# A change to a kernel

A Trainium2 kernel in Tile. Each change is traced through the code before it is run; then its result is given, and at the end why.

## The inputs

From the reference program:

~~~python
D_MODEL = 2048
BATCH = 1
SEQ = 256
DEPTH = 1
CHUNK = 64
QUERY_BLOCK = 128
SB_HEADS = 8
SB_HEAD_DIM = 128
MLA_HEADS = 8
MLA_NOPE_DIM = 128
MLA_ROPE_DIM = 64
MLA_V_DIM = 128
MLA_Q_RANK = 768
MLA_KV_RANK = 512
N_BRANCHES = 2
D_FF = -(-8 * D_MODEL // (3 * 256)) * 256
ROPE_THETA = 10000.0
NORM_EPS = 1e-6
NEG_INF = -1e30
SB_WIDTH = SB_HEADS * SB_HEAD_DIM
MLA_QK_DIM = MLA_NOPE_DIM + MLA_ROPE_DIM
IN_WIDTHS = [SB_WIDTH, SB_WIDTH, SB_WIDTH, MLA_Q_RANK, MLA_KV_RANK, MLA_ROPE_DIM, N_BRANCHES * D_MODEL]
D_IN = int(sum(IN_WIDTHS))
IN_OFFSETS = [int(o) for o in np.cumsum(IN_WIDTHS)[:-1]]
kernel_name = "sandwich_gated_stickbreaking_mla_swiglu"
_drawn_inputs = setup_inputs
def setup_inputs(seed: int = 0) -> dict:
    key = jax.random.key(seed)
    ks = jax.random.split(key, 20)
    f32 = jnp.float32
    def w(k, shape, fan_in):
        return jax.random.normal(k, shape, f32) * fan_in ** -0.5
    def gain(k, dim):
        return 1.0 + 0.1 * jax.random.normal(k, (DEPTH, dim), f32)
    x = jax.random.normal(ks[0], (BATCH, SEQ, D_MODEL), f32)
    offsets = jax.random.randint(ks[1], (BATCH, 1), 0, 4096) * CHUNK
    positions = (offsets + jnp.arange(SEQ, dtype=jnp.int32)[None, :]).astype(jnp.int32)
    return {
        "x": x,
        "positions": positions,
        "norm_pre_mix": gain(ks[2], D_MODEL),
        "w_in": w(ks[3], (DEPTH, D_MODEL, D_IN), D_MODEL),
        "b_gate": 0.1 * jax.random.normal(ks[4], (DEPTH, N_BRANCHES * D_MODEL), f32),
        "q_norm": gain(ks[5], MLA_Q_RANK),
        "w_uq": w(ks[6], (DEPTH, MLA_Q_RANK, MLA_HEADS * MLA_QK_DIM), MLA_Q_RANK),
        "kv_norm": gain(ks[7], MLA_KV_RANK),
        "w_ukv": w(ks[8], (DEPTH, MLA_KV_RANK, MLA_HEADS * (MLA_NOPE_DIM + MLA_V_DIM)), MLA_KV_RANK),
        "w_o_sb": w(ks[9], (DEPTH, SB_WIDTH, D_MODEL), SB_WIDTH),
        "w_o_mla": w(ks[10], (DEPTH, MLA_HEADS * MLA_V_DIM, D_MODEL), MLA_HEADS * MLA_V_DIM),
        "w_out": w(ks[11], (DEPTH, D_MODEL, D_MODEL), D_MODEL),
        "norm_post_mix": gain(ks[12], D_MODEL),
        "norm_pre_ffn": gain(ks[13], D_MODEL),
        "w_gate_up": w(ks[14], (DEPTH, D_MODEL, 2 * D_FF), D_MODEL),
        "w_down": w(ks[15], (DEPTH, D_FF, D_MODEL), D_FF),
        "norm_post_ffn": gain(ks[16], D_MODEL),
    }
def setup_inputs(seed=0):
    import zlib
    import numpy as np
    out = dict(_drawn_inputs(seed))
    spreads = {}
    factors = {'q_norm': 3.112}
    for name, (base, spread) in spreads.items():
        noise = np.random.default_rng([zlib.crc32(name.encode()), seed]).standard_normal(out[name].shape)
        drawn = base * np.exp(spread * noise) if base else spread * noise
        out[name] = __import__('jax').numpy.asarray(drawn.astype(out[name].dtype))
    for name, factor in factors.items():
        out[name] = (out[name] * factor).astype(out[name].dtype)
    return out
~~~

## The kernel

This version passes the check below. Parts that the changes do not touch are left out, as marked.

~~~python
import math
from contextlib import ExitStack
import numpy as np
import concourse.bass as bass
import concourse.tile as tile
from concourse import mybir
from concourse.masks import make_identity
from concourse._compat import with_exitstack
F32 = mybir.dt.float32
F32R = mybir.dt.float32r
I32 = mybir.dt.int32
AF = mybir.ActivationFunctionType
ALU = mybir.AluOpType
AX = mybir.AxisListType
P = 128
D = 2048
T = 256
NH = 8
KD = D // P
FF = 5632
KF = FF // P
EPS = 1e-6
COLS = (("norm_pre_mix", KD), ("q_norm", 6), ("kv_norm", 4), ("b_gate", 32), ("norm_pre_ffn", KD), ("inv_freq", 1))
NEG = -1e30
MAGIC = 1.5 * 2.0 ** 23
LIM = 0.49999997
LATE = 4
TURN = 7
GP = (1,)
HOLD = 1
SB_SCALE = 128 ** -0.5
MLA_SCALE = 192 ** -0.5
TWO_PI = 2.0 * math.pi
INV_2PI_BITS = 0x28BE60DB9391054A7F09D5F47D4D377036D8A5664F10E4107F9458EAF7AEF1586DC91B8E909374B8
INV_2PI_LEN = 320
def inv_two_pi_chunks(n):
    out, pos = [], 2
    for j in range(n):
        chunk = (INV_2PI_BITS >> (INV_2PI_LEN - pos - 12)) & 0xFFF
        out.append(float(chunk) * 2.0 ** -(pos + 12))
        pos += 12
    return out
@with_exitstack
def block_kernel(ctx: ExitStack, tc: tile.TileContext, a: dict, out: bass.AP):
    nc = tc.nc
    V, S, G, TE = nc.vector, nc.scalar, nc.gpsimd, nc.tensor
    const = ctx.enter_context(tc.tile_pool(name="const", bufs=1))
    big = ctx.enter_context(tc.tile_pool(name="big", bufs=1))
    wp = ctx.enter_context(tc.tile_pool(name="wp", bufs=3))
    sl = ctx.enter_context(tc.tile_pool(name="sl", bufs=52))
    tmp = ctx.enter_context(tc.tile_pool(name="tmp", bufs=2))
    pmm = ctx.enter_context(tc.tile_pool(name="pmm", bufs=2, space=bass.MemoryType.PSUM))
    pat = ctx.enter_context(tc.tile_pool(name="pat", bufs=4, space=bass.MemoryType.PSUM))
    def slot(name, dt=F32):
        return sl.tile([P, 2, T], dt, tag="slot", name=name)
    def at_bank(name):
        return pat.tile([P, 512], F32, tag="at", name=name)
    def mm_pair(name):
        return pmm.tile([P, 2, 512], F32, tag="mm", name=name)
    S.preload_act_table_set("sqrt_and_others")
    packed = const.tile([P, sum(n for _, n in COLS)], F32, tag="packed", name="packed")
    nc.sync.dma_start(packed, a["columns"])
    cols, at = {}, 0
    for name, n in COLS:
        cols[name] = packed[:, at:at + n]
        at += n
    gpre = cols["norm_pre_mix"]
    ones = const.tile([P, P], F32, tag="ones", name="ones")
    V.memset(ones, 1.0)
    streams, split_ins = {}, [None, None]
    def unit(stream, cols_n, cuts=1, eng=None, first=None):
        off = streams.get(stream, 0)
        streams[stream] = off + P * cols_n
        src = a[stream][off:off + P * cols_n].rearrange("(p c) -> p c", p=P)
        raw = wp.tile([P, 1024], F32, tag="raw", name=f"raw_{stream}_{off}", bufs=4)
        hi = wp.tile([P, 1024], F32R, tag="hi", name=f"hi_{stream}_{off}", bufs=4)
        lo = wp.tile([P, 1024], F32R, tag="lo", name=f"lo_{stream}_{off}", bufs=4)
        w = cols_n // cuts
        for c in range(cuts):
            cs = slice(c * w, c * w + w)
            if first:
                first(c)
            nc.sync.dma_start(raw[:, cs], src[:, cs])
            split_ins[0] = S.activation(hi[:, cs], raw[:, cs], AF.Copy)
            mi = (eng or V).tensor_tensor(lo[:, cs], raw[:, cs], hi[:, cs].bitcast(F32), op=ALU.subtract)
            if eng is None:
                split_ins[1] = mi
        return hi, lo
    xs = big.tile([P, KD, 2, T], F32R, tag="A", name="xs")
    xT = [None] * 8
    def load_x(k, n):
        if k % 2 == 0:
            xT[k // 2] = slot(f"xT{k // 2}")
        x_t = xT[k // 2]
        i = k % 2
        nc.sync.dma_start(x_t[:, i:i + n], a["xT"][:, k:k + n, :])
        for i in range(i, i + n):
            S.activation(xs[:, k, 0], x_t[:, i], AF.Copy, scale=gpre[:, k:k + 1])
            V.scalar_tensor_tensor(xs[:, k, 1], x_t[:, i], gpre[:, k:k + 1], xs[:, k, 0].bitcast(F32),
                                   op0=ALU.mult, op1=ALU.subtract)
            k += 1
    def rsqrt(r, v):
        t = slot("newton").rearrange("p a b -> p (a b)")[:, :r.free_size()]
        S.activation(r, v, AF.Sqrt)
        V.reciprocal(r, r)
        V.tensor_tensor(t, r, r, op=ALU.mult)
        V.tensor_tensor(t, t, v, op=ALU.mult)
        V.tensor_scalar(t, t, -0.5, 1.5, op0=ALU.mult, op1=ALU.add)
        V.tensor_tensor(r, r, t, op=ALU.mult)
    def row_sums(acc, name):
        ps = at_bank(f"{name}_row")
        TE.matmul(ps[:, :T], lhsT=ones, rhs=acc, start=True, stop=True)
        return ps[:, :T]
    def col_sums(acc, name):
        ps = at_bank(f"{name}_col")
        for t in range(2):
            TE.matmul(ps[:, t:t + 1], lhsT=acc[:, t * P:(t + 1) * P], rhs=ones[:, 0:1], start=t == 0, stop=True,
                      skip_group_check=True)
        return ps[:, 0:2]
    hooks, count = {}, [0]
    def at_unit(u, *fns):
        hooks.setdefault(u, []).extend(fns)
    def unit_done(mm):
        u = count[0]
        count[0] += 1
        with tc.issue_after(mm.ins), tc.issue_after(split_ins[0].ins), tc.issue_after(split_ins[1].ins):
            for fn in hooks.pop(u, ()):
                fn()
    def pair(name, stream, K, per, rhs, first=None, eng=None, middle=None, after=None):
        ps = mm_pair(f"{name}_ps")
        for u in range(K // per):
            cuts = (4 if u == 0 else 2) if first else 1
            with ExitStack() as order:
                if after and u >= after[0]:
                    for ins in after[1:]:
                        order.enter_context(tc.issue_after(ins))
                hi, lo = unit(stream, per * 2 * P, cuts, eng(u) if eng else None, first and (lambda c: first(u, c)))
            for i in range(per):
                k = u * per + i
                if middle and i == per // 2:
                    middle(u)
                for j in range(2):
                    o = (i * 2 + j) * P
                    r = rhs(k)
                    TE.matmul(ps[:, j, :], lhsT=hi[:, o:o + P], rhs=r, start=k == 0, stop=False,
                              skip_group_check=True)
                    mm = TE.matmul(ps[:, j, 0:T], lhsT=lo[:, o:o + P], rhs=r[:, 0], start=False, stop=k == K - 1,
                                   skip_group_check=True)
            unit_done(mm)
        return ps
    def fold(ps, row, out_t):
        tb = tmp.tile([P, 2, T], F32, tag="t2", name="tb", bufs=6)
        S.activation(tb, ps[:, :, T:], AF.Copy)
        V.tensor_tensor(out_t, ps[:, :, 0:T], tb, op=ALU.add)
        if row is not None:
            V.tensor_tensor(out_t, out_t, row[:, None, :].to_broadcast([P, 2, T]), op=ALU.mult)
    def token(name, stream, K, lhs, done=None):
        if done:
            ps = [mm_pair(f"{name}_ps{t}")[:, 0] for t in range(2)]
        else:
            both = mm_pair(f"{name}_ps")
            ps = [both[:, t] for t in range(2)]
        n = K // 2
        late = LATE if done else 0
        order = [(u, t) for u in range(n - late) for t in range(2)]
        order += [(u, t) for t in range(2) for u in range(n - late, n)]
        w = {}
        for u, t in order:
            if u not in w:
                w[u] = unit(stream, 1024)
            hi, lo = w[u]
            ts = slice(t * P, t * P + P)
            for i in range(2):
                k = u * 2 + i
                l = lhs(k)
                cs = slice(i * 512, i * 512 + 512)
                TE.matmul(ps[t], lhsT=l[:, 0, ts], rhs=hi[:, cs], start=k == 0, stop=False)
                TE.matmul(ps[t], lhsT=l[:, 1, ts], rhs=hi[:, cs], start=False, stop=False)
                mm = TE.matmul(ps[t], lhsT=l[:, 0, ts], rhs=lo[:, cs], start=False, stop=k == K - 1)
            if t == 1:
                unit_done(mm)
            if done and u == n - 1:
                done(ps[t], t)
        return ps
    xk = lambda k: xs[:, k]
    def load_first(u, c):
        if u == 0:
            load_x(c, 1)
        else:
            load_x(4 * u + 2 * c, 2)
    r0 = const.tile([P, T], F32, tag="r", name="r0")
    r0c = const.tile([P, 2], F32, tag="r0c", name="r0c")
# ... lines 193 to 195 left out
    r0c_sq = const.tile([P, 2], F32, tag="r0c_sq", name="r0c_sq")
    acc_x = []
    def x_stats():
        ssx = slot("ssx")
        for c in range(8):
            sq = ssx if c == 0 else tmp.tile([P, 2, T], F32, tag="t2", name=f"sq{c}", bufs=6)
            S.activation(sq, xT[c], AF.Square)
            if c:
                G.tensor_tensor(ssx, ssx, sq, op=ALU.add)
            yield
        acc = slot("ssx1")[:, 0]
        G.tensor_tensor(acc, ssx[:, 0], ssx[:, 1], op=ALU.add)
        acc_x.append(acc)
    def x_scale():
        acc = acc_x[0]
        v = slot("vx")[:, 0]
        V.tensor_scalar(v, row_sums(acc, "x"), 1.0 / D, EPS, op0=ALU.mult, op1=ALU.add)
        rsqrt(r0, v)
        vc = const.tile([P, 2], F32, tag="vxc", name="vxc")
        V.tensor_scalar(vc, col_sums(acc, "x"), 1.0 / D, EPS, op0=ALU.mult, op1=ALU.add)
        rsqrt(r0c, vc)
        V.tensor_tensor(r0_sq[:, 0], r0, r0, op=ALU.mult)
        V.tensor_tensor(r0c_sq, r0c, r0c, op=ALU.mult)
        V.tensor_scalar_mul(r0q, r0, SB_SCALE)
    ident = const.tile([P, P], F32, tag="ident", name="ident")
    negones = const.tile([P, P], F32, tag="negones", name="negones")
    negT = const.tile([P, P], F32, tag="negT", name="negT")
    negT_r = const.tile([P, P], F32R, tag="negT_r", name="negT_r")
    negones_r = const.tile([P, P], F32R, tag="negones_r", name="negones_r")
    perm = const.tile([P, P], F32, tag="perm", name="perm")
    mask = const.tile([P, 384], F32, tag="mask", name="mask")
    sgn = const.tile([P, 1], F32, tag="sgn", name="sgn")
# ... lines 228 to 234 left out
        G.affine_select(negT, negones, pattern=[[-1, P]], compare_op=ALU.is_ge, fill=0.0, base=0,
                        channel_multiplier=1)
# ... lines 237 to 249 left out
        V.tensor_tensor(a2, a1, ang, op=ALU.subtract)
        V.tensor_tensor(a1, a1, a2, op=ALU.subtract)
        V.tensor_tensor(a2, ang, a1, op=ALU.subtract)
        def wrap(t):
            V.tensor_scalar(pf, t, MAGIC, -MAGIC, op0=ALU.add, op1=ALU.add)
            V.tensor_tensor(t, t, pf, op=ALU.subtract)
# ... lines 256 to 260 left out
        V.tensor_tensor(turn, turn, pf, op=ALU.subtract)
# ... lines 262 to 276 left out
        S.activation(sint, turn, AF.Sin, scale=TWO_PI)
        S.activation(cost, cost, AF.Sin, scale=TWO_PI)
# ... lines 279 to 287 left out
    lat = {}
    for nm, n in (("q", 6), ("kv", 4)):
        acc = slot(f"acc_{nm}")[:, 0]
        g = cols[f"{nm}_norm"]
        for p in range(n // 2):
            first = nm == "q" and p == 0
            ps = pair(f"lat_{nm}{p}", "w_lat", KD, 4, xk, load_first if first else None)
            s = tmp.tile([P, 2, T], F32, tag="t2", name="s", bufs=6)
            fold(ps, None, s)
            sq = tmp.tile([P, 2, T], F32, tag="t2", name="sq", bufs=6)
# ... lines 298 to 310 left out
        lat[nm] = acc
    def rope_of(raw, name):
        ps = at_bank(f"{name}_sw")
        TE.matmul(ps[:, :T], lhsT=perm, rhs=raw, start=True, stop=True)
        u = tmp.tile([P, 2, T], F32, tag="t2", name="u", bufs=6)
        u1, u2 = u[:, 0], u[:, 1]
        V.tensor_tensor(u1, raw, cost, op=ALU.mult)
        V.tensor_tensor(u2, ps[:, :T], sint, op=ALU.mult)
        return u1, u2
    kps = at_bank("kr_ps")
    for u in range(2):
        hi, lo = unit("w_kr", 1024)
        for i in range(8):
            k = u * 8 + i
            TE.matmul(kps, lhsT=hi[:, i * P:i * P + P], rhs=xs[:, k], start=k == 0, stop=False, skip_group_check=True)
            mm = TE.matmul(kps[:, 0:T], lhsT=lo[:, i * P:i * P + P], rhs=xs[:, k, 0], start=False, stop=k == KD - 1,
                           skip_group_check=True)
        unit_done(mm)
    kraw = slot("kraw")[:, 0]
    def take_k():
        kb = slot("kb")[:, 0]
        S.activation(kb, kps[:, T:], AF.Copy)
        V.tensor_tensor(kraw, kps[:, 0:T], kb, op=ALU.add)
        V.tensor_tensor(kraw, kraw, r0, op=ALU.mult)
    at_unit(count[0] + 1, take_k)
    qsb, ksb, vsb = [], [], []
    def proj_q(p):
        ps = pair(f"q_sb{p}", "w_q", KD, 4, xk)
        t = slot(f"q_sb{p}")
        fold(ps, r0q, t)
        qsb.append(t)
    def proj_k(p):
        ps = pair(f"k_sb{p}", "w_k", KD, 4, xk)
        t = slot(f"k_sb{p}")
        fold(ps, r0, t)
        ksb.append(t)
    def proj_v(c):
        ps = token(f"v_sb{c}", "w_v", KD, xk)
        for t in range(2):
            v = slot(f"v_sb{c}{t}")
            V.tensor_scalar_mul(v.rearrange("p a b -> p (a b)"), ps[t], r0c[:, t:t + 1])
            vsb.append(v)
    def rope_k():
        u1, u2 = rope_of(kraw, "k")
        V.tensor_tensor(krr, u1, u2, op=ALU.add)
    at_unit(26, rope_k)
    rlat = slot("rlat")
    rq, rkv = rlat[:, 0], rlat[:, 1]
    rkvc = const.tile([P, 2], F32, tag="rkvc", name="rkvc")
    def lat_scale(r, sums, acc, r_x, r_x_sq, n, name, scale=None):
        v = slot(f"v_{name}").rearrange("p a b -> p (a b)")[:, :r.free_size()]
        V.scalar_tensor_tensor(v, sums(acc, name), 1.0 / n, r_x_sq, op0=ALU.mult, op1=ALU.mult)
        V.tensor_scalar_add(v, v, EPS)
        rsqrt(r, v)
        V.tensor_tensor(r, r, r_x, op=ALU.mult)
        if scale:
            V.tensor_scalar_mul(r, r, scale)
    at_unit(25, lambda: lat_scale(rq, row_sums, lat["q"], r0, r0_sq[:, 0], 768, "q", MLA_SCALE))
    at_unit(29, lambda: lat_scale(rkv, row_sums, lat["kv"], r0, r0_sq[:, 0], 512, "kv"))
    at_unit(32, lambda: lat_scale(rkvc, col_sums, lat["kv"], r0c, r0c_sq, 512, "kvc"))
    for p in range(4):
        proj_q(p)
    qn, kn, vm, qz = [], [], [], []
    for p in range(4):
        ps = pair(f"qn{p}", "w_uqn", 6, 3, lambda k: lat["q", k])
# ... lines 376 to 378 left out
    for p in range(4):
        z = slot(f"qz{p}")
        G.memset(z[64:128, 0], 0.0)
        G.memset(z[0:64, 1], 0.0)
        qz.append(z)
    def rope_q(p, s):
        for j in range(2):
            u1, u2 = rope_of(s[:, j], f"q{p}{j}")
            z = qz[2 * p + j]
            V.tensor_tensor(z[0:64, 0], u1[0:64], u2[0:64], op=ALU.add)
            V.tensor_tensor(z[64:128, 1], u1[64:128], u2[64:128], op=ALU.add)
    for p in range(2):
        ps = pair(f"qr{p}", "w_uqr", 6, 3, lambda k: lat["q", k])
        s = tmp.tile([P, 2, T], F32, tag="t2", name="s", bufs=6)
        fold(ps, rq, s)
        at_unit(count[0] + 1, lambda p=p, s=s: rope_q(p, s))
    for p in range(4):
        ps = pair(f"kn{p}", "w_ukn", 4, 4, lambda k: lat["kv", k])
        t = slot(f"kn{p}")
        fold(ps, rkv, t)
        kn.append(t)
    for c in range(2):
        ps = token(f"vm{c}", "w_ukv", 4, lambda k: lat["kv", k])
        for t in range(2):
            v = slot(f"vm{c}{t}")
            V.tensor_scalar_mul(v.rearrange("p a b -> p (a b)"), ps[t], rkvc[:, t:t + 1])
            vm.append(v)
    def vpart(v, h, t):
        return v[2 * (h // 4) + t].rearrange("p a b -> p (a b)")[:, (h % 4) * P:(h % 4) * P + P]
    def split_to(t, ps):
        S.activation(t[:, 0], ps, AF.Copy)
        V.tensor_tensor(t[:, 1], ps, t[:, 0].bitcast(F32), op=ALU.subtract)
    ymla, ysb = [None] * NH, [None] * NH
    part = {}
    def mla_scores(h):
        p, j = h // 2, h % 2
        q, k, z = qn[p][:, j], kn[p][:, j], qz[p][:, j]
        s = at_bank(f"s{h}")
        for l, r in ((q, k), (z, krr)):
            TE.matmul(s[:, 0:128], lhsT=l[:, 0:128], rhs=r[:, 0:128], start=r is k, stop=r is krr,
                      skip_group_check=True)
            TE.matmul(s[:, 128:384], lhsT=l[:, 128:256], rhs=r, start=False, stop=r is krr, skip_group_check=True)
        mx = tmp.tile([P, 4], F32, tag="mx", name="mx", bufs=3)
        e = slot(f"e{h}").rearrange("p a b -> p (a b)")[:, 0:384]
# ... lines 423 to 431 left out
    def mla_turn(h):
        e = part[h]
        pt = at_bank(f"pt{h}")
        for i, o in ((0, 0), (1, 128), (2, 256)):
            TE.transpose(pt[:, o:o + 128], e[:, i * 128:i * 128 + 128], ident)
        pT = slot(f"pT{h}").rearrange("p a b -> p (a b)")[:, 0:384]
        S.activation(pT, pt[:, 0:384], AF.Copy)
        part[h] = pT
    def mla_values(h):
        pT = part[h]
        y = at_bank(f"ym{h}")
        TE.matmul(y[:, 0:T], lhsT=vpart(vm, h, 0), rhs=pT[:, 0:256], start=True, stop=False, skip_group_check=True)
        TE.matmul(y[:, 128:T], lhsT=vpart(vm, h, 1), rhs=pT[:, 256:384], start=False, stop=True, skip_group_check=True)
        t = slot(f"ymla{h}", F32R)
        split_to(t, y[:, 0:T])
        ymla[h] = t
    last_exp = [None]
    def flat(t):
        return t.rearrange("p a b -> p (a b)")
    def below_diagonal(x):
        G.affine_select(x, x, pattern=[[0, 2], [1, P]], compare_op=ALU.is_gt, fill=0.0, base=0, channel_multiplier=-1)
# ... lines 453 to 521 left out
    for jj in range(16):
        ps = pair(f"gate{jj}", "w_gate", KD, 4, xk)
        t = slot(f"gate{jj}")
        fold(ps, r0, t)
        gates.append(t)
    xres = []
    for t in range(2):
        for n in range(4):
            x_t = slot(f"x{t}{n}")
            G.dma_start(x_t.rearrange("p a b -> p (a b)"), a["x"][t * P:(t + 1) * P, n * 512:(n + 1) * 512])
            xres.append(x_t)
    gpost = []
    for n in range(4):
        g_t = slot(f"gpost{n}")
        G.dma_start(g_t.rearrange("p a b -> p (a b)"),
                    a["norm_post_mix"][n * 512:(n + 1) * 512].partition_broadcast(P))
        G.tensor_scalar_mul(g_t, g_t, -1.0)
        gpost.append(g_t)
    gffn = []
    for n in range(4):
        g_t = slot(f"gffn{n}")
        G.dma_start(g_t.rearrange("p a b -> p (a b)"),
                    a["norm_pre_ffn"][n * 512:(n + 1) * 512].partition_broadcast(P))
        gffn.append(g_t)
    mixed = []
    for jj in range(16):
        gt = gates[jj]
        with tc.issue_after(last_exp[0].ins):
            for b in range(2):
                S.activation(gt[:, b], gt[:, b], AF.Sigmoid, bias=cols["b_gate"][:, 16 * b + jj:16 * b + jj + 1])
        ps = mm_pair(f"wo{jj}_ps")
        for u in range(2):
            hi, lo = unit("w_o", 1024)
            for i in range(4):
                k = u * 4 + i
                for j in range(2):
                    o = (i * 2 + j) * P
                    r = (ysb, ymla)[j][k]
                    TE.matmul(ps[:, j, :], lhsT=hi[:, o:o + P], rhs=r, start=k == 0, stop=False, skip_group_check=True)
                    mm = TE.matmul(ps[:, j, 0:T], lhsT=lo[:, o:o + P], rhs=r[:, 0], start=False, stop=k == 7,
                                   skip_group_check=True)
            unit_done(mm)
        s = tmp.tile([P, 2, T], F32, tag="t2", name="s", bufs=6)
        fold(ps, None, s)
        V.tensor_tensor(s, s, gt, op=ALU.mult)
        V.tensor_tensor(s[:, 0], s[:, 0], s[:, 1], op=ALU.add)
        m = slot(f"mixed{jj}", F32R)
# ... lines 569 to 571 left out
    ss1 = const.tile([P, 2, 4], F32, tag="ss1", name="ss1")
    ss2 = const.tile([P, 2, 4], F32, tag="ss2", name="ss2")
    mg, hres = {}, {}
    hs = big.tile([P, KD, 2, T], F32R, tag="A", name="hs")
    gf = cols["norm_pre_ffn"]
    def squares(ss, x, t, n):
        sq = tmp.tile([P, 512], F32, tag="t2", name="sqo", bufs=6)
        S.activation(sq, x, AF.Square, accum_out=ss[:, t, n:n + 1])
    ready = [None]
    def neg_rsqrt(ss, t, name, between=None):
        r, v, p, y = [const.tile([P, 1], F32, tag=f"{name}{i}{t}", name=f"{name}{i}{t}") for i in range(4)]
        V.tensor_reduce(p, ss[:, t, 0:3], axis=AX.X, op=ALU.add)
        V.tensor_scalar(p, p, 4.0 / D, 4.0 * EPS, op0=ALU.mult, op1=ALU.add)
        V.tensor_scalar(v, ss[:, t, 3:4], 4.0 / D, p, op0=ALU.mult, op1=ALU.add)
        act = S.activation(y, v, AF.Sqrt)
        if between:
            between()
        V.reciprocal(y, y)
        V.scalar_tensor_tensor(r, y, v, y, op0=ALU.mult, op1=ALU.mult)
        ready[0] = act.ins, V.scalar_tensor_tensor(r, r, 3.0, y, op0=ALU.subtract, op1=ALU.mult).ins
        return r
    def mg_part(ps, t, n):
        mg[t, n] = flat(slot(f"mg{t}{n}"))
        V.tensor_tensor(mg[t, n], ps, flat(gpost[n]), op=ALU.mult)
    r1s = [None, None]
    def after_mix(ps, t):
        squares(ss1, ps, t, 3)
        r1s[t] = neg_rsqrt(ss1, t, "r1", None if t else lambda: mg_part(ps, t, 3))
        if t == 0:
            for n in range(4):
                residual(0, n)
        else:
            tp = first_residual()
            with tc.issue_after(ready[0][1]):
                first_parts(tp)
                mg_part(ps, 1, 3)
                for n in range(1, 4):
                    turned(0, n)
    hgs = {}
    def residual(t, n):
        x_t = flat(xres[t * 4 + n])
        hres[t, n] = x_t
        V.scalar_tensor_tensor(x_t, mg[t, n], r1s[t], x_t, op0=ALU.mult, op1=ALU.add)
        hg = tmp.tile([P, 512], F32, tag="t2", name="hg", bufs=6)
        G.tensor_tensor(hg, x_t, flat(gffn[n]), op=ALU.mult)
        hgs[t, n] = hg
    def turned(t, n):
        ts = slice(t * P, t * P + P)
        tp = at_bank(f"tp{n}{t}")
        for kk in range(4):
            TE.transpose(tp[:, kk * P:kk * P + P], hgs[t, n][:, kk * P:kk * P + P], ident)
        ks = slice(4 * n, 4 * n + 4)
        tp = tp.rearrange("p (k t) -> p k t", t=P)
        S.activation(hs[:, ks, 0, ts], tp, AF.Copy)
        V.tensor_tensor(hs[:, ks, 1, ts], tp, hs[:, ks, 0, ts].bitcast(F32), op=ALU.subtract)
    def first_residual():
        x_t = flat(xres[4])
        hres[1, 0] = x_t
        tp = at_bank("tp01")
        for k in range(4):
            c = slice(k * P, k * P + P)
            h = V.scalar_tensor_tensor(x_t[:, c], mg[1, 0][:, c], r1s[1], x_t[:, c], op0=ALU.mult, op1=ALU.add)
            TE.transpose(tp[:, c], x_t[:, c], ident)
        ready[0] = ready[0][0], h.ins
        return tp
    def first_parts(tp):
        ts = slice(P, 2 * P)
        for k in range(4):
            S.activation(hs[:, k, 0, ts], tp[:, k * P:k * P + P], AF.Copy, scale=gf[:, k:k + 1])
        for k in range(4):
            V.scalar_tensor_tensor(hs[:, k, 1, ts], tp[:, k * P:k * P + P], gf[:, k:k + 1],
                                   hs[:, k, 0, ts].bitcast(F32), op0=ALU.mult, op1=ALU.subtract)
    def later_residual(u):
        if u < 3:
            residual(1, u + 1)
            turned(1, u + 1)
    at_unit(count[0] + 2, lambda: S.preload_act_table_set("sqrt_and_others"))
    for n in range(3):
        ps = token(f"wout{n}", "w_out", KD, lambda k: mixed[k])
        for t in range(2):
            squares(ss1, ps[t], t, n)
            mg_part(ps[t], t, n)
    at_unit(count[0] + TURN, lambda: turned(0, 0))
    token("wout3", "w_out", KD, lambda k: mixed[k], after_mix)
    r2 = const.tile([P, T], F32, tag="r", name="r2")
    def ffn_squares(t):
        for n in range(4):
            squares(ss2, hres[t, n], t, n)
    def ffn_scale():
        r2ps = at_bank("r2_ps")
        for t in range(2):
            r2c = neg_rsqrt(ss2, t, "r2")
            r2b = slot(f"r2b{t}")[:, 0, 0:P]
            V.tensor_scalar_mul(r2b, negones, r2c)
            TE.matmul(r2ps[:, t * P:t * P + P], lhsT=r2b, rhs=ident, start=t == 0, stop=True, skip_group_check=True)
        V.tensor_copy(r2, r2ps[:, :T])
    at_unit(count[0] + 4, lambda: ffn_squares(0))
    at_unit(count[0] + 5, lambda: ffn_squares(1))
    at_unit(count[0] + 6, ffn_scale)
    hid = []
    def hidden(f, ps):
        s = tmp.tile([P, 2, T], F32, tag="t2", name="s", bufs=6)
        fold(ps, r2, s)
        S.activation(s[:, 0], s[:, 0], AF.Silu)
        V.tensor_tensor(s[:, 0], s[:, 0], s[:, 1], op=ALU.mult)
        t = slot(f"hid{f}", F32R)
        S.activation(t[:, 0], s[:, 0], AF.Copy)
        V.tensor_tensor(t[:, 1], s[:, 0], t[:, 0].bitcast(F32), op=ALU.subtract)
        hid.append(t)
    r1_ready = ready[0]
    waiting = []
    for f in range(KF):
        waiting.append((f, pair(f"gu{f}", "w_gu", KD, 4, lambda k: hs[:, k], eng=(lambda u: G if u in GP else None) if f == 0 else None,
                                middle=later_residual if f == 0 else None,
                                after=(HOLD, *r1_ready) if f == 0 else None)))
        if f > 0:
            while waiting:
                hidden(*waiting.pop(0))
    at_unit(count[0] + 2, lambda: S.preload_act_table_set("sqrt_and_others"))
    fin = big.tile([P, 3, D], F32, tag="A", name="fin")
    gout, fo = [fin[:, 2, n * 512:(n + 1) * 512] for n in range(4)], {}
    G.dma_start(fin[:, 2], a["norm_post_ffn"].partition_broadcast(P))
    G.tensor_scalar_mul(fin[:, 2], fin[:, 2], -1.0)
    ss3 = const.tile([P, 2, 4], F32, tag="ss3", name="ss3")
    def fo_part(ps, t, n):
        fo[t, n] = fin[:, t, n * 512:(n + 1) * 512]
        V.tensor_tensor(fo[t, n], ps, gout[n], op=ALU.mult)
    def finish(ps, t):
        squares(ss3, ps, t, 3)
        r3 = neg_rsqrt(ss3, t, "r3", lambda: fo_part(ps, t, 3))
        for n in (3, 0, 1, 2):
            o = fo[t, n]
            if n == 3:
                S.activation(o, o, AF.Copy, scale=r3)
                G.tensor_tensor(o, o, hres[t, n], op=ALU.add)
            else:
                V.scalar_tensor_tensor(o, o, r3, hres[t, n], op0=ALU.mult, op1=ALU.add)
            (S if n == 3 else nc.sync).dma_start(out[t * P:(t + 1) * P, n * 512:(n + 1) * 512], o)
    for n in range(3):
        ps = token(f"wd{n}", "w_down", KF, lambda k: hid[k])
# ... lines 712 to 714 left out
    token("wd3", "w_down", KF, lambda k: hid[k], finish)
def _feature_units(w, order, per):
    k = w.shape[0] // P
    u = w.reshape(k // per, per, P, w.shape[1])[..., order]
    u = u.reshape(k // per, per, P, len(order) // 256, 256)
    return np.ascontiguousarray(u.transpose(3, 0, 2, 1, 4)).reshape(-1)
def _token_units(w):
    k, n = w.shape[0] // P, w.shape[1] // 512
    return np.ascontiguousarray(w.reshape(k // 2, 2, P, n, 512).transpose(3, 0, 2, 1, 4)).reshape(-1)
def _columns(v):
    return np.ascontiguousarray(v.reshape(-1, P).T)
def _lay_out(x, positions, norm_pre_mix, w_in, b_gate, q_norm, w_uq, kv_norm, w_ukv, w_o_sb, w_o_mla, w_out,
             norm_post_mix, norm_pre_ffn, w_gate_up, w_down, norm_post_ffn):
    ar = np.arange
    inv_freq = np.tile((10000.0 ** (-ar(32) / 32)).astype(np.float32), 4).reshape(P, 1)
    x2 = x.reshape(T, D)
    w = w_in[0]
    uq, ukv, gu = w_uq[0], w_ukv[0], w_gate_up[0]
    kr = w[:, 4352:4416]
    kr2 = np.concatenate([kr, kr], axis=1).reshape(2, 8, P, P).transpose(0, 2, 1, 3)
    j = ar(16)[:, None]
    gate_order = np.concatenate([4416 + j * P + ar(P), 4416 + D + j * P + ar(P)], axis=1).reshape(-1)
    uqh = uq.reshape(768, NH, 192)
    ukvh = ukv.reshape(512, NH, 256)
    wo = np.stack([w_o_sb[0], w_o_mla[0]], axis=1).reshape(8, P, 2, 16, P)
    wo = wo.reshape(2, 4, P, 2, 16, P).transpose(4, 0, 2, 1, 3, 5)
    jf = ar(KF)[:, None]
    gu_order = np.concatenate([jf * P + ar(P), FF + jf * P + ar(P)], axis=1).reshape(-1)
    return {
        "xT": np.ascontiguousarray(x2.T.reshape(KD, P, T).transpose(1, 0, 2)),
        "x": np.ascontiguousarray(x2),
        "positions": np.ascontiguousarray(positions.reshape(T)),
        "columns": np.ascontiguousarray(np.concatenate(
            [_columns(norm_pre_mix), _columns(q_norm), _columns(kv_norm), _columns(b_gate), _columns(norm_pre_ffn),
             inv_freq], axis=1)),
        "norm_pre_ffn": norm_pre_ffn.reshape(D),
        "norm_post_mix": norm_post_mix.reshape(D),
        "norm_post_ffn": norm_post_ffn.reshape(D),
        "w_lat": _feature_units(w, 3072 + ar(1280), 4),
        "w_kr": np.ascontiguousarray(kr2).reshape(-1),
        "w_q": _feature_units(w, ar(1024), 4),
        "w_k": _feature_units(w, 1024 + ar(1024), 4),
        "w_v": _token_units(w[:, 2048:3072]),
        "w_gate": _feature_units(w, gate_order, 4),
        "w_uqn": _feature_units(uqh[:, :, :128].reshape(768, 1024), ar(1024), 3),
        "w_uqr": _feature_units(uqh[:, :, 128:].reshape(768, 512), ar(512), 3),
        "w_ukn": _feature_units(ukvh[:, :, :128].reshape(512, 1024), ar(1024), 4),
        "w_ukv": _token_units(ukvh[:, :, 128:].reshape(512, 1024)),
        "w_o": np.ascontiguousarray(wo).reshape(-1),
        "w_out": _token_units(w_out[0]),
        "w_gu": _feature_units(gu, gu_order, 4),
        "w_down": _token_units(w_down[0]),
    }
def build(arrays):
    import concourse.bacc as bacc
    nc = bacc.Bacc("TRN2", target_bir_lowering=False, num_devices=1)
    a = {}
    for name, v in arrays.items():
        a[name] = nc.dram_tensor(f"in_{name}", v.shape, mybir.dt.from_np(v.dtype), kind="ExternalInput").ap()
    out = nc.dram_tensor("out_h", (T, D), F32, kind="ExternalOutput").ap()
    with tile.TileContext(nc) as tc:
        block_kernel(tc, a, out)
    return nc
def kernel(**inputs):
    from concourse.bass_utils import run_bass_kernel_spmd
    arrays = _lay_out(**{n: np.asarray(v) for n, v in inputs.items()})
    nc = build(arrays)
    r = run_bass_kernel_spmd(nc, [{f"in_{n}": v for n, v in arrays.items()}], core_ids=[0])
    return r.results[0]["out_h"].reshape(1, T, D)
~~~

## The check

Each version is built for the chip and then run in the instruction-level simulator with its race detector on. The run must end, and the outputs must be finite and agree with the reference within bounds. A version can fail by a data race, a semaphore race, a deadlock, NaN or inf, wrong values, a read of memory that it has not written, or a refusal by the build. The simulator fills memory that was never written with NaN and refuses most reads of bytes that still belong to an earlier tile. Tile gives a tile its slot at its first write; tiles of one tag take their slots in the order in which the code first writes them, while other ready work may be reordered; a deadlock over slots is found when the kernel is built.

## Change 1, to the kernel above

~~~diff
--- before.py
+++ after.py
@@ -25,9 +25,10 @@
 MAGIC = 1.5 * 2.0 ** 23
 LIM = 0.49999997
 LATE = 4
-TURN = 7
-GP = (1,)
-HOLD = 1
+AHEAD = 4
+HEAD0 = 6
+HEAD = 2
+TAIL = 2
 SB_SCALE = 128 ** -0.5
 MLA_SCALE = 192 ** -0.5
 TWO_PI = 2.0 * math.pi
@@ -68,7 +69,7 @@
     ones = const.tile([P, P], F32, tag="ones", name="ones")
     V.memset(ones, 1.0)
     streams, split_ins = {}, [None, None]
-    def unit(stream, cols_n, cuts=1, eng=None, first=None):
+    def unit(stream, cols_n, cuts=1, first=None):
         off = streams.get(stream, 0)
         streams[stream] = off + P * cols_n
         src = a[stream][off:off + P * cols_n].rearrange("(p c) -> p c", p=P)
@@ -82,9 +83,7 @@
                 first(c)
             nc.sync.dma_start(raw[:, cs], src[:, cs])
             split_ins[0] = S.activation(hi[:, cs], raw[:, cs], AF.Copy)
-            mi = (eng or V).tensor_tensor(lo[:, cs], raw[:, cs], hi[:, cs].bitcast(F32), op=ALU.subtract)
-            if eng is None:
-                split_ins[1] = mi
+            split_ins[1] = V.tensor_tensor(lo[:, cs], raw[:, cs], hi[:, cs].bitcast(F32), op=ALU.subtract)
         return hi, lo
     xs = big.tile([P, KD, 2, T], F32R, tag="A", name="xs")
     xT = [None] * 8
@@ -126,19 +125,13 @@
         with tc.issue_after(mm.ins), tc.issue_after(split_ins[0].ins), tc.issue_after(split_ins[1].ins):
             for fn in hooks.pop(u, ()):
                 fn()
-    def pair(name, stream, K, per, rhs, first=None, eng=None, middle=None, after=None):
+    def pair(name, stream, K, per, rhs, first=None):
         ps = mm_pair(f"{name}_ps")
         for u in range(K // per):
             cuts = (4 if u == 0 else 2) if first else 1
-            with ExitStack() as order:
-                if after and u >= after[0]:
-                    for ins in after[1:]:
-                        order.enter_context(tc.issue_after(ins))
-                hi, lo = unit(stream, per * 2 * P, cuts, eng(u) if eng else None, first and (lambda c: first(u, c)))
+            hi, lo = unit(stream, per * 2 * P, cuts, first and (lambda c: first(u, c)))
             for i in range(per):
                 k = u * per + i
-                if middle and i == per // 2:
-                    middle(u)
                 for j in range(2):
                     o = (i * 2 + j) * P
                     r = rhs(k)
@@ -174,15 +167,16 @@
                 k = u * 2 + i
                 l = lhs(k)
                 cs = slice(i * 512, i * 512 + 512)
-                TE.matmul(ps[t], lhsT=l[:, 0, ts], rhs=hi[:, cs], start=k == 0, stop=False)
-                TE.matmul(ps[t], lhsT=l[:, 1, ts], rhs=hi[:, cs], start=False, stop=False)
-                mm = TE.matmul(ps[t], lhsT=l[:, 0, ts], rhs=lo[:, cs], start=False, stop=k == K - 1)
+                TE.matmul(ps[t], lhsT=l[0][:, ts], rhs=hi[:, cs], start=k == 0, stop=False)
+                TE.matmul(ps[t], lhsT=l[1][:, ts], rhs=hi[:, cs], start=False, stop=False)
+                mm = TE.matmul(ps[t], lhsT=l[0][:, ts], rhs=lo[:, cs], start=False, stop=k == K - 1)
             if t == 1:
                 unit_done(mm)
             if done and u == n - 1:
                 done(ps[t], t)
         return ps
     xk = lambda k: xs[:, k]
+    halves = lambda x: (x[:, 0], x[:, 1])
     def load_first(u, c):
         if u == 0:
             load_x(c, 1)
@@ -345,7 +339,7 @@
         fold(ps, r0, t)
         ksb.append(t)
     def proj_v(c):
-        ps = token(f"v_sb{c}", "w_v", KD, xk)
+        ps = token(f"v_sb{c}", "w_v", KD, lambda k: halves(xk(k)))
         for t in range(2):
             v = slot(f"v_sb{c}{t}")
             V.tensor_scalar_mul(v.rearrange("p a b -> p (a b)"), ps[t], r0c[:, t:t + 1])
@@ -398,7 +392,7 @@
         fold(ps, rkv, t)
         kn.append(t)
     for c in range(2):
-        ps = token(f"vm{c}", "w_ukv", 4, lambda k: lat["kv", k])
+        ps = token(f"vm{c}", "w_ukv", 4, lambda k: halves(lat["kv", k]))
         for t in range(2):
             v = slot(f"vm{c}{t}")
             V.tensor_scalar_mul(v.rearrange("p a b -> p (a b)"), ps[t], rkvc[:, t:t + 1])
@@ -537,12 +531,6 @@
                     a["norm_post_mix"][n * 512:(n + 1) * 512].partition_broadcast(P))
         G.tensor_scalar_mul(g_t, g_t, -1.0)
         gpost.append(g_t)
-    gffn = []
-    for n in range(4):
-        g_t = slot(f"gffn{n}")
-        G.dma_start(g_t.rearrange("p a b -> p (a b)"),
-                    a["norm_pre_ffn"][n * 512:(n + 1) * 512].partition_broadcast(P))
-        gffn.append(g_t)
     mixed = []
     for jj in range(16):
         gt = gates[jj]
@@ -596,97 +584,110 @@
     r1s = [None, None]
     def after_mix(ps, t):
         squares(ss1, ps, t, 3)
-        r1s[t] = neg_rsqrt(ss1, t, "r1", None if t else lambda: mg_part(ps, t, 3))
-        if t == 0:
+        r1s[t] = neg_rsqrt(ss1, t, "r1", lambda: mg_part(ps, t, 3))
+        with tc.issue_after(ready[0][1]):
             for n in range(4):
-                residual(0, n)
-        else:
-            tp = first_residual()
-            with tc.issue_after(ready[0][1]):
-                first_parts(tp)
-                mg_part(ps, 1, 3)
-                for n in range(1, 4):
-                    turned(0, n)
-    hgs = {}
+                residual(t, n)
     def residual(t, n):
         x_t = flat(xres[t * 4 + n])
         hres[t, n] = x_t
         V.scalar_tensor_tensor(x_t, mg[t, n], r1s[t], x_t, op0=ALU.mult, op1=ALU.add)
-        hg = tmp.tile([P, 512], F32, tag="t2", name="hg", bufs=6)
-        G.tensor_tensor(hg, x_t, flat(gffn[n]), op=ALU.mult)
-        hgs[t, n] = hg
     def turned(t, n):
         ts = slice(t * P, t * P + P)
         tp = at_bank(f"tp{n}{t}")
         for kk in range(4):
-            TE.transpose(tp[:, kk * P:kk * P + P], hgs[t, n][:, kk * P:kk * P + P], ident)
+            TE.transpose(tp[:, kk * P:kk * P + P], hres[t, n][:, kk * P:kk * P + P], ident)
         ks = slice(4 * n, 4 * n + 4)
         tp = tp.rearrange("p (k t) -> p k t", t=P)
         S.activation(hs[:, ks, 0, ts], tp, AF.Copy)
         V.tensor_tensor(hs[:, ks, 1, ts], tp, hs[:, ks, 0, ts].bitcast(F32), op=ALU.subtract)
-    def first_residual():
-        x_t = flat(xres[4])
-        hres[1, 0] = x_t
-        tp = at_bank("tp01")
-        for k in range(4):
-            c = slice(k * P, k * P + P)
-            h = V.scalar_tensor_tensor(x_t[:, c], mg[1, 0][:, c], r1s[1], x_t[:, c], op0=ALU.mult, op1=ALU.add)
-            TE.transpose(tp[:, c], x_t[:, c], ident)
-        ready[0] = ready[0][0], h.ins
-        return tp
-    def first_parts(tp):
-        ts = slice(P, 2 * P)
-        for k in range(4):
-            S.activation(hs[:, k, 0, ts], tp[:, k * P:k * P + P], AF.Copy, scale=gf[:, k:k + 1])
-        for k in range(4):
-            V.scalar_tensor_tensor(hs[:, k, 1, ts], tp[:, k * P:k * P + P], gf[:, k:k + 1],
-                                   hs[:, k, 0, ts].bitcast(F32), op0=ALU.mult, op1=ALU.subtract)
-    def later_residual(u):
-        if u < 3:
-            residual(1, u + 1)
-            turned(1, u + 1)
     at_unit(count[0] + 2, lambda: S.preload_act_table_set("sqrt_and_others"))
     for n in range(3):
-        ps = token(f"wout{n}", "w_out", KD, lambda k: mixed[k])
+        ps = token(f"wout{n}", "w_out", KD, lambda k: halves(mixed[k]))
         for t in range(2):
             squares(ss1, ps[t], t, n)
             mg_part(ps[t], t, n)
-    at_unit(count[0] + TURN, lambda: turned(0, 0))
-    token("wout3", "w_out", KD, lambda k: mixed[k], after_mix)
-    r2 = const.tile([P, T], F32, tag="r", name="r2")
+    at_unit(count[0] + 6, lambda: turned(0, 0))
+    token("wout3", "w_out", KD, lambda k: halves(mixed[k]), after_mix)
+    r2s = [None, None]
     def ffn_squares(t):
         for n in range(4):
             squares(ss2, hres[t, n], t, n)
-    def ffn_scale():
-        r2ps = at_bank("r2_ps")
-        for t in range(2):
-            r2c = neg_rsqrt(ss2, t, "r2")
-            r2b = slot(f"r2b{t}")[:, 0, 0:P]
-            V.tensor_scalar_mul(r2b, negones, r2c)
-            TE.matmul(r2ps[:, t * P:t * P + P], lhsT=r2b, rhs=ident, start=t == 0, stop=True, skip_group_check=True)
-        V.tensor_copy(r2, r2ps[:, :T])
-    at_unit(count[0] + 4, lambda: ffn_squares(0))
-    at_unit(count[0] + 5, lambda: ffn_squares(1))
-    at_unit(count[0] + 6, ffn_scale)
+    def ffn_scale(t):
+        r2s[t] = const.tile([P, 1], F32, tag=f"r2p{t}", name=f"r2p{t}")
+        V.tensor_scalar_mul(r2s[t], neg_rsqrt(ss2, t, "r2"), -1.0)
     hid = []
-    def hidden(f, ps):
-        s = tmp.tile([P, 2, T], F32, tag="t2", name="s", bufs=6)
-        fold(ps, r2, s)
-        S.activation(s[:, 0], s[:, 0], AF.Silu)
-        V.tensor_tensor(s[:, 0], s[:, 0], s[:, 1], op=ALU.mult)
-        t = slot(f"hid{f}", F32R)
-        S.activation(t[:, 0], s[:, 0], AF.Copy)
-        V.tensor_tensor(t[:, 1], s[:, 0], t[:, 0].bitcast(F32), op=ALU.subtract)
-        hid.append(t)
-    r1_ready = ready[0]
-    waiting = []
-    for f in range(KF):
-        waiting.append((f, pair(f"gu{f}", "w_gu", KD, 4, lambda k: hs[:, k], eng=(lambda u: G if u in GP else None) if f == 0 else None,
-                                middle=later_residual if f == 0 else None,
-                                after=(HOLD, *r1_ready) if f == 0 else None)))
-        if f > 0:
-            while waiting:
-                hidden(*waiting.pop(0))
+    def up_unit(c, k):
+        off = streams.get("w_gu", 0)
+        streams["w_gu"] = off + P * 1024
+        src = a["w_gu"][off:off + P * 1024].rearrange("(p c) -> p c", p=P)
+        raw = wp.tile([P, 1024], F32, tag="raw", name=f"raw_w_gu_{off}", bufs=4)
+        nc.sync.dma_start(raw, src)
+        g = gf[:, k:k + 1]
+        if c == 0 and k < AHEAD:
+            hi, lo = [[flat(slot(f"{nm}_w_gu_{off}_{j}", F32R)) for j in range(2)] for nm in ("hi", "lo")]
+            for j in range(2):
+                cs = slice(j * 512, j * 512 + 512)
+                split_ins[0] = S.activation(hi[j], raw[:, cs], AF.Copy, scale=g)
+                split_ins[1] = V.scalar_tensor_tensor(lo[j], raw[:, cs], g, hi[j].bitcast(F32), op0=ALU.mult,
+                                                      op1=ALU.subtract)
+            return hi, lo
+        hi = wp.tile([P, 1024], F32R, tag="hi", name=f"hi_w_gu_{off}", bufs=4)
+        lo = wp.tile([P, 1024], F32R, tag="lo", name=f"lo_w_gu_{off}", bufs=4)
+        split_ins[0] = S.activation(hi, raw, AF.Copy, scale=g)
+        split_ins[1] = V.scalar_tensor_tensor(lo, raw, g, hi.bitcast(F32), op0=ALU.mult, op1=ALU.subtract)
+        return [[x[:, j * 512:j * 512 + 512] for j in range(2)] for x in (hi, lo)]
+    def up_out(ps, t, hts):
+        s = tmp.tile([P, 512], F32, tag="t2", name="s", bufs=6)
+        S.activation(s, ps[:, 0], AF.Silu, scale=r2s[t])
+        ht = tmp.tile([P, 512], F32, tag="t2", name="ht", bufs=6)
+        V.scalar_tensor_tensor(ht, ps[:, 1], r2s[t], s, op0=ALU.mult, op1=ALU.mult)
+        hts.append(ht)
+    def up_turn(c, hts, i):
+        tp = at_bank(f"ht{c}{i}")
+        for j in range(2):
+            f = 2 * i + j
+            for t in range(2):
+                o = j * T + t * P
+                TE.transpose(tp[:, o:o + P], hts[t][:, f * P:f * P + P], ident)
+        hi, lo = slot(f"hidh{c}{i}", F32R), slot(f"hidl{c}{i}", F32R)
+        tp = tp.rearrange("p (j t) -> p j t", j=2)
+        S.activation(hi, tp, AF.Copy)
+        V.tensor_tensor(lo, tp, hi.bitcast(F32), op=ALU.subtract)
+        for j in range(2):
+            hid.append((hi[:, j], lo[:, j]))
+    def up(c):
+        head, tail = (HEAD0 if c == 0 else HEAD), TAIL
+        order = [(k, t) for t in range(2) for k in range(head)]
+        order += [(k, t) for k in range(head, KD - tail) for t in range(2)]
+        order += [(k, t) for t in range(2) for k in range(KD - tail, KD)]
+        ps, w, hts = {}, {}, []
+        for k, t in order:
+            if t not in ps:
+                ps[t] = mm_pair(f"gu{c}_ps{t}")
+            if k not in w:
+                w[k] = up_unit(c, k)
+            if c == 0 and (t, k) in turns:
+                for n in turns[t, k]:
+                    turned(t, n)
+            hi, lo = w[k]
+            ts = slice(t * P, t * P + P)
+            for j in range(2):
+                TE.matmul(ps[t][:, j], lhsT=hs[:, k, 0, ts], rhs=hi[j], start=k == 0, stop=False)
+                TE.matmul(ps[t][:, j], lhsT=hs[:, k, 1, ts], rhs=hi[j], start=False, stop=False)
+                mm = TE.matmul(ps[t][:, j], lhsT=hs[:, k, 0, ts], rhs=lo[j], start=False, stop=k == KD - 1)
+            if t == 1:
+                unit_done(mm)
+            if k == KD - 1:
+                up_out(ps[t], t, hts)
+        for i in range(2):
+            at_unit(count[0] + 1 + i, lambda i=i: up_turn(c, hts, i))
+    turns = {(0, 0): (1,), (0, 2): (2,), (0, 4): (3,), (1, 0): (0, 1), (1, 3): (2,), (1, 6): (3,)}
+    for t in range(2):
+        at_unit(count[0] + 6 + t, lambda t=t: ffn_squares(t))
+        at_unit(count[0] + 8 + t, lambda t=t: ffn_scale(t))
+    for c in range(KF // 4):
+        up(c)
     at_unit(count[0] + 2, lambda: S.preload_act_table_set("sqrt_and_others"))
     fin = big.tile([P, 3, D], F32, tag="A", name="fin")
     gout, fo = [fin[:, 2, n * 512:(n + 1) * 512] for n in range(4)], {}
@@ -738,8 +739,6 @@
     ukvh = ukv.reshape(512, NH, 256)
     wo = np.stack([w_o_sb[0], w_o_mla[0]], axis=1).reshape(8, P, 2, 16, P)
     wo = wo.reshape(2, 4, P, 2, 16, P).transpose(4, 0, 2, 1, 3, 5)
-    jf = ar(KF)[:, None]
-    gu_order = np.concatenate([jf * P + ar(P), FF + jf * P + ar(P)], axis=1).reshape(-1)
     return {
         "xT": np.ascontiguousarray(x2.T.reshape(KD, P, T).transpose(1, 0, 2)),
         "x": np.ascontiguousarray(x2),
@@ -762,7 +761,7 @@
         "w_ukv": _token_units(ukvh[:, :, 128:].reshape(512, 1024)),
         "w_o": np.ascontiguousarray(wo).reshape(-1),
         "w_out": _token_units(w_out[0]),
-        "w_gu": _feature_units(gu, gu_order, 4),
+        "w_gu": np.ascontiguousarray(gu.reshape(KD, P, 2, KF // 4, 512).transpose(3, 0, 1, 2, 4)).reshape(-1),
         "w_down": _token_units(w_down[0]),
     }
 def build(arrays):
~~~

### Trace

1. Hunks in order.
 - Constants: `TURN`, `GP`, `HOLD` go; `AHEAD`, `HEAD0`, `HEAD`, `TAIL` come.
 - `unit` and `pair` lose `eng`, `middle`, `after`.
 - `token` indexes its left operand as `l[0]`, `l[1]`; `halves` is new, used for `w_v`, `w_ukv`, `w_out`.
 - The four `gffn` slots go.
 - `after_mix`, `residual`, `turned` are reworked; `first_residual`, `first_parts`, `later_residual` go.
 - `r2` and its matmul become `r2s[t]`, two `[P,1]` const tiles.
 - `up_unit`, `up_out`, `up_turn`, `up` replace the gate/up loop, using tags `slot`, `raw`, `hi`, `lo`, `t2`, `mm`, `at`.
 - The `w_gu` host layout changes.

2. Signatures. `unit(stream, per * 2 * P, cuts, first and (lambda c: first(u, c)))` matches `unit(stream, cols_n, cuts=1, first=None)`; the lambda runs inside the call, so `u` is current. Other printed calls pass two arguments. Printed uses of `hgs`, `r1_ready`, `waiting`, `gffn`, `r2`, `TURN` all go with their definitions. `gf = cols["norm_pre_ffn"]` stays.

3. `token` callers. `xs[:, k]` and `mixed[k]` are `[P,2,T]`, so `halves` gives two `[P,T]` parts; `lat["kv", k]` was indexed `l[:, 0, ts]` before, so it splits alike. `w_down` passes `hid[k]`, now a tuple `(hi[:, j], lo[:, j])`, without `halves`. All match `l[0][:, ts]`.

4. Host layout against the stream. `gu.reshape(KD, P, 2, 11, 512).transpose(3,0,1,2,4)` yields `[c,k,p,2,512]`; 2·11·512 = 11264 = 2·FF. Each `up_unit` reads P·1024 elements, row p holding 512 gate then 512 up columns. Are units requested in the order c, then k? For c = 0: k = 0..5 at t = 0, then the t = 1 head (already in `w`), then 6..13 at t = 0 first, then 14, 15. For c = 5, head 2: 0, 1, then 2..13, then 14, 15. Ascending, so `off` matches.

5. Is `hs` written before each read? `turned(0,0)` hangs on unit `count + 6` of `wout3`. There n = 8, late = 4: `unit_done` fires at t = 1 for u = 0..3, then `after_mix(ps,0)` runs after u = 7, t = 0, then t = 1 continues u = 4, 5, 6. Hook 6 thus runs after `hres[0,0]` is set. It fills k 0..3, t = 0. In `up(0)`, key `(t,k)`: (0,0) turns n = 1 (k 4..7), (0,2) n = 2 (k 8..11), (0,4) n = 3 (k 12..15). For t = 1: (1,0) turns n = 0 and 1 before k = 0; (1,3) n = 2 before k = 8; (1,6) n = 3, k 12..15, before k = 12. Each key occurs in `order`, and `turned` precedes the matmuls of its trip. `hres[1,*]` comes from `after_mix(ps,1)`, before `up(0)`. Every column has its writer first.

6. `r2s[t]`: could `up_out` take `None`? Count after `wout3` is U. In `up(0)` unit U+k ends at the t = 1 trip of k. `ffn_squares` run at U+6, U+7; `ffn_scale` at U+8, U+9. `up_out(ps[0],0)` is at (15,0), after units 0..13. Both scales exist by then. `neg_rsqrt` gives (y·v·y − 3)·y with y = 1/(2·sqrt(ms+eps)), about −1/sqrt; times −1.0 it is positive, as the new use needs.

7. Arithmetic. Before, g multiplied h. Now `hi = round(raw*g)`, `lo = raw*g - hi`, with g column k on partitions p, feature k·128 + p, the row of unit k. The matmul has `hs` tokens as the stationary operand, so the output is tokens × 512, and `r2s[t]` per partition is the token scale: `Silu(r2*gate)` times `up*r2`. The first residual for t = 1 formerly put `gf` in `first_parts`; that path is gone, so g enters once everywhere.

8. `after_mix` signs: `gpost` is negated and `r1s` is negative, so mg·r1 + x is right. `mg_part(ps,t,3)` now runs as `between` for both t, so `mg[t,3]` exists before `residual(t,3)`.

9. `up_turn`: four transposes into one bank at `j*T + t*P`; source `hts[t][:, f*P:]`, f = 2i + j. `hi[:, j]` is 128 features × 256 tokens. `hid` index 4c + 2i + j equals row block of `w_down`. The last chunk's turns are hooked to units 1 and 2 of `wd0`; `hid[40]` is first wanted at u = 20. The closures keep their own `c` and `hts`.

10. Slots: can 52 lock? At c = 0, live at most xres 8 + mixed 16 + mg 8 + gpost 4 = 36, plus 4 units × 4 = 16: exactly 52. The 36 free themselves through `wout3` and residuals, none of which waits on the 16. Later hid takes 11·2·2 = 44, with 8 hres: 52 again, and the 16 are freed after chunk 0. The `r2b` slots are gone. No cycle.

11. `wp` has 4 `hi` and 4 `lo`. `wout3` holds four late units; k = 4, 5 need two of them, freed by its t = 1 matmuls, which precede the `up` matmuls and need nothing from them. In c = 0 the head keeps only k = 4, 5 there while 6 enters; in later chunks at most about three are live. `t2`: two `ht` outlive the chunk by three units, with one `s` each; six suffice.

12. PSUM. `mm` is two tiles of two banks; `up` takes both, t = 0 first, and the next chunk's `ps[0]` waits for `up_out` of the former. j = 0 and j = 1 are separate 2 KiB banks, each with one `start` at k = 0. The Trainium skill (PSUM) says a first matmul clears bits over its whole bank; no second group shares these banks. N is 512, one bank.

13. Operand legality. `scalar_tensor_tensor(ht, ps[:, 1], r2s[t], s)` has one PSUM tensor; the skill's limit of one holds. `lo` from `raw`, `g`, `hi` is all SBUF at partition 0. GpSimd gets no PSUM operand. Matmul operands `hs`, `hi`, `lo` are F32R, written as F32R. `hi.bitcast(F32)` is on a whole tile, while printed code bitcasts slices; tiles already take `rearrange` and `free_size` directly, so this is slight doubt only.

14. Tag `A`: `fin` follows `hs` and its first write waits on the last `hs` matmul of chunk 10, which does not need `fin`. Space growth is two `[P,1]` const tiles. `issue_after(ready[0][1])` names an earlier Vector instruction. Left-out lines (angles, constants, scores, weights) decide nothing here.

15. Weighing: no fault was found. The riskiest access is the t = 1 read of `hs` at k = 12..15, closed by `(1, 6): (3,)`; next is the exact 52-slot count, closed by step 10. The forecast is a pass, with residual doubt over builder behaviour at the full slot pool.

Verdict before the run: it passes the check (chance of passing: 87 in 100).

### Result

The version passed the check. It also gave the right result on a Trainium2 chip.

## Why change 1 passed

A near version read memory that it had not written, or went out of bounds:

~~~text
RuntimeError: Attempt to read data for sbuf tensor hs_5282 (id: 861) accessed memory that's potentially conflicting with
  - xs_81 (line 90, id: 8)
~~~

From that version to this one:

~~~diff
--- before.py
+++ after.py
@@ -70,5 +70,5 @@
     V.memset(ones, 1.0)
     streams, split_ins = {}, [None, None]
-    def unit(stream, cols_n, cuts=1, eng=None, first=None):
+    def unit(stream, cols_n, cuts=1, first=None):
         off = streams.get(stream, 0)
         streams[stream] = off + P * cols_n
@@ -84,7 +84,5 @@
             nc.sync.dma_start(raw[:, cs], src[:, cs])
             split_ins[0] = S.activation(hi[:, cs], raw[:, cs], AF.Copy)
-            mi = (eng or V).tensor_tensor(lo[:, cs], raw[:, cs], hi[:, cs].bitcast(F32), op=ALU.subtract)
-            if eng is None:
-                split_ins[1] = mi
+            split_ins[1] = V.tensor_tensor(lo[:, cs], raw[:, cs], hi[:, cs].bitcast(F32), op=ALU.subtract)
         return hi, lo
     xs = big.tile([P, KD, 2, T], F32R, tag="A", name="xs")
@@ -128,17 +126,11 @@
             for fn in hooks.pop(u, ()):
                 fn()
-    def pair(name, stream, K, per, rhs, first=None, eng=None, middle=None, after=None):
+    def pair(name, stream, K, per, rhs, first=None):
         ps = mm_pair(f"{name}_ps")
         for u in range(K // per):
             cuts = (4 if u == 0 else 2) if first else 1
-            with ExitStack() as order:
-                if after and u >= after[0]:
-                    for ins in after[1:]:
-                        order.enter_context(tc.issue_after(ins))
-                hi, lo = unit(stream, per * 2 * P, cuts, eng(u) if eng else None, first and (lambda c: first(u, c)))
+            hi, lo = unit(stream, per * 2 * P, cuts, first and (lambda c: first(u, c)))
             for i in range(per):
                 k = u * per + i
-                if middle and i == per // 2:
-                    middle(u)
                 for j in range(2):
                     o = (i * 2 + j) * P
@@ -616,4 +608,5 @@
             squares(ss1, ps[t], t, n)
             mg_part(ps[t], t, n)
+    at_unit(count[0] + 6, lambda: turned(0, 0))
     token("wout3", "w_out", KD, lambda k: halves(mixed[k]), after_mix)
     r2s = [None, None]
~~~

`turns` never lists block n = 0 for t = 0: key `(0, 0)` holds only `(1,)`. The columns `hs[:, 0:4, :, 0:128]` are therefore written only by `at_unit(count[0] + 6, lambda: turned(0, 0))`, placed before `wout3`. In `wout3` n = 8 and late = 4, so `unit_done` fires for u = 0..3, then `after_mix(ps, 0)` sets `hres[0, 0]` after u = 7 at t = 0, then t = 1 runs u = 4, 5, 6. Hook 6 is the seventh call, so the turn follows its source and precedes `up(0)`.

The near version lacks that line; the other differing lines only drop unused parameters. Its first matmuls at `(k, t) = (0, 0)` then read parts of `hs` with no writer. `hs` shares tag "A", one buffer, with `xs`, so those bytes still belong to `xs`, which is what the message names: `hs_5282` against `xs_81`. The message does not name the reading instruction; likely it is one of these matmuls, for k 0..3 at t = 0. The rule, that most reads of an earlier tile's bytes are refused, comes from the check's text, and that this one was from the message; the missing writer comes from the code. The kernel before the change hooked the same turn one unit later, as `at_unit(count[0] + TURN, lambda: turned(0, 0))` with `TURN = 7`.

The trace in hindsight. Step 5 decided it: it found that `turned(0,0)` hangs on unit `count + 6`, ran the seven `unit_done` calls correctly, and matched every other block to a `turns` key. One sentence of step 10 is too wide: of the 36 slots only the 28 of `mixed`, `mg` and `gpost` free themselves there, because the 8 `xres` slots become `hres` and stay until `finish`, as that step's own second count has it; its conclusion holds. Recounted: 8 + 16 + 8 + 4 = 36 slots, plus 4 × 4 = 16, gives 52; 11·2·2 = 44, plus 8 `hres`, gives 52 again. The pass settles the doubts over the full slot pool (step 10) and over `hi.bitcast(F32)` on a whole tile (step 13). Step 15 singled out the t = 1 read of k = 12..15, while the near version broke on k 0..3 at t = 0, which step 5 had already closed. Step 14 set the left-out lines aside without resting on them.

To carry over. When a change fills a tile piecewise from a table of trips plus a separately registered hook, list every block and name its one writer. A block missing from the table depends wholly on that hook firing before the first read.
